# A change to a kernel

A Trainium2 kernel in Tile. Each change is traced through the code before it is run; then its result is given, and at the end why.

## The reference

~~~python
import jax, jax.numpy as jnp
from jax import lax
import numpy as np
D_MODEL = 1024
BATCH = 1
SEQ = 1024
DEPTH = 2
CHUNK = 64
N_META = 16
EPS = 1e-6
GLA_HEADS = 4
GLA_DV = D_MODEL // 2 // GLA_HEADS
GLA_DK = GLA_DV // 2
GLA_LOWRANK = 16
GLA_TAU = 16.0
FOX_DH = 64
FOX_HEADS = D_MODEL // 2 // FOX_DH
Q_BLOCK = 128
FORGET_BIAS_INIT = 4.0
D_FF = 128 * (-(-8 * D_MODEL // (3 * 128)))
CONV_W = 3
GLA_WIDTH = GLA_HEADS * GLA_DV
FOX_WIDTH = FOX_HEADS * FOX_DH
MIX_WIDTH = GLA_WIDTH + FOX_WIDTH
IN_SIZES = (GLA_HEADS * GLA_DK, GLA_HEADS * GLA_DK, GLA_WIDTH, GLA_WIDTH, GLA_LOWRANK,
            FOX_WIDTH, FOX_WIDTH, FOX_WIDTH, FOX_HEADS)
N_IN = sum(IN_SIZES)
kernel_name = "hymba_style_gla_fox_convffn_streaming"
def rms_norm(x, g):
    xf = x.astype(jnp.float32)
    y = xf * lax.rsqrt(jnp.mean(xf * xf, axis=-1, keepdims=True) + EPS)
    return (y * g.astype(jnp.float32)).astype(x.dtype)
def chunk_kv_summary(k, v, log_a):
    log_b = jnp.cumsum(log_a, axis=3)
    log_end = log_b[:, :, :, -1:, :]
    u = jnp.einsum('bhntk,bhntv->bhnkv', k * jnp.exp(log_end - log_b), v)
    return u, jnp.exp(log_end[:, :, :, 0, :])
def gla_chunk_causal(q, k, v, log_a):
    B, L, H, _ = q.shape
    dv = v.shape[-1]
    n_chunks = (L - N_META) // CHUNK
    def split(t):
        t = jnp.transpose(t.astype(jnp.float32), (0, 2, 1, 3))
        d = t.shape[-1]
        return (t[:, :, :N_META].reshape(B, H, 1, N_META, d),
                t[:, :, N_META:].reshape(B, H, n_chunks, CHUNK, d))
    q_m, q_r = split(q)
    k_m, k_r = split(k)
    v_m, v_r = split(v)
    a_m, a_r = split(log_a)
    u_m, _ = chunk_kv_summary(k_m, v_m, a_m)
    s_meta = u_m[:, :, 0]
    u_r, decay_r = chunk_kv_summary(k_r, v_r, a_r)
    def step(s, inp):
        u_c, d_c = inp
        s = d_c[..., None] * s + u_c
        return s, s
    _, states = lax.scan(step, s_meta, (jnp.moveaxis(u_r, 2, 0), jnp.moveaxis(decay_r, 2, 0)))
    states = jnp.moveaxis(states, 0, 2)
    o_m = jnp.einsum('bhtk,bhkv->bhtv', q_m[:, :, 0], s_meta)
    o_r = jnp.einsum('bhntk,bhnkv->bhntv', q_r, states).reshape(B, H, n_chunks * CHUNK, dv)
    o = jnp.concatenate([o_m, o_r], axis=2)
    return jnp.transpose(o, (0, 2, 1, 3))
def forgetting_attention(q, k, v, log_f):
    B, L, H, dh = q.shape
    n_blk = -(-L // Q_BLOCK)
    pad = n_blk * Q_BLOCK - L
    c = jnp.cumsum(log_f.astype(jnp.float32), axis=1)
    c_k = jnp.transpose(c, (0, 2, 1))
    c_q = jnp.pad(c, ((0, 0), (0, pad), (0, 0)), mode='edge')
    q_pad = jnp.pad(q.astype(jnp.float32) * dh ** -0.5, ((0, 0), (0, pad), (0, 0), (0, 0)))
    q_blocks = jnp.moveaxis(q_pad.reshape(B, n_blk, Q_BLOCK, H, dh), 1, 0)
    c_blocks = jnp.moveaxis(jnp.transpose(c_q.reshape(B, n_blk, Q_BLOCK, H), (0, 1, 3, 2)), 1, 0)
    kf = k.astype(jnp.float32)
    vf = v.astype(jnp.float32)
    key_pos = jnp.arange(L)
    def block(inp):
        q_b, c_b, start = inp
        logits = (jnp.einsum('bqhd,bkhd->bhqk', q_b, kf)
                  + c_b[..., None] - c_k[:, :, None, :])
        q_pos = start + jnp.arange(Q_BLOCK)
        logits = jnp.where(key_pos[None, :] <= q_pos[:, None], logits, -jnp.inf)
        return jnp.einsum('bhqk,bkhd->bqhd', jax.nn.softmax(logits, axis=-1), vf)
    out = lax.map(block, (q_blocks, c_blocks, jnp.arange(n_blk) * Q_BLOCK))
    out = jnp.moveaxis(out, 0, 1).reshape(B, n_blk * Q_BLOCK, H, dh)
    return out[:, :L]
def conv_ffn(x, w_up, conv_w, conv_b, w_down):
    h = x @ w_up
    L = h.shape[1]
    hp = jnp.pad(h, ((0, 0), (CONV_W - 1, 0), (0, 0)))
    hc = conv_b
    for j in range(CONV_W):
        hc = hc + hp[:, j:j + L] * conv_w[j]
    u, g = jnp.split(hc, 2, axis=-1)
    return (jax.nn.silu(g) * u) @ w_down
def setup_inputs(seed: int = 0) -> dict:
    key = jax.random.key(seed)
    ks = jax.random.split(key, 16)
    def nrm(k, shape, scale):
        return jax.random.normal(k, shape, jnp.float32) * scale
    return {
        'x': nrm(ks[0], (BATCH, SEQ, D_MODEL), 1.0),
        'meta_tokens': nrm(ks[1], (N_META, D_MODEL), 1.0),
        'attn_norm': 1.0 + nrm(ks[2], (DEPTH, D_MODEL), 0.02),
        'w_in': nrm(ks[3], (DEPTH, D_MODEL, N_IN), D_MODEL ** -0.5),
        'w_alpha_up': nrm(ks[4], (DEPTH, GLA_LOWRANK, GLA_HEADS * GLA_DK), GLA_LOWRANK ** -0.5),
        'b_alpha': nrm(ks[5], (DEPTH, GLA_HEADS * GLA_DK), 0.1),
        'b_forget': FORGET_BIAS_INIT + nrm(ks[6], (DEPTH, FOX_HEADS), 0.5),
        'gla_norm': 1.0 + nrm(ks[7], (DEPTH, GLA_WIDTH), 0.02),
        'fox_norm': 1.0 + nrm(ks[8], (DEPTH, FOX_WIDTH), 0.02),
        'w_out': nrm(ks[9], (DEPTH, MIX_WIDTH, D_MODEL), MIX_WIDTH ** -0.5),
        'ffn_norm': 1.0 + nrm(ks[10], (DEPTH, D_MODEL), 0.02),
        'w_up': nrm(ks[11], (DEPTH, D_MODEL, 2 * D_FF), D_MODEL ** -0.5),
        'conv_w': nrm(ks[12], (DEPTH, CONV_W, 2 * D_FF), CONV_W ** -0.5),
        'conv_b': nrm(ks[13], (DEPTH, 2 * D_FF), 0.02),
        'w_down': nrm(ks[14], (DEPTH, D_FF, D_MODEL), D_FF ** -0.5),
        'final_norm': 1.0 + nrm(ks[15], (D_MODEL,), 0.02),
    }
def reference(x, meta_tokens, attn_norm, w_in, w_alpha_up, b_alpha, b_forget, gla_norm,
              fox_norm, w_out, ffn_norm, w_up, conv_w, conv_b, w_down, final_norm):
    B = x.shape[0]
    meta = jnp.broadcast_to(meta_tokens[None].astype(x.dtype), (B, N_META, D_MODEL))
    h = jnp.concatenate([meta, x], axis=1)
    L = h.shape[1]
    cuts = np.cumsum(IN_SIZES)[:-1].tolist()
    for i in range(DEPTH):
        xn = rms_norm(h, attn_norm[i])
        gq, gk, gv, gr, glr, fq, fk, fv, ff = jnp.split(xn @ w_in[i], cuts, axis=-1)
        log_a = jax.nn.log_sigmoid((glr @ w_alpha_up[i] + b_alpha[i]).astype(jnp.float32)) / GLA_TAU
        o_gla = gla_chunk_causal(gq.reshape(B, L, GLA_HEADS, GLA_DK) * GLA_DK ** -0.5,
                                 gk.reshape(B, L, GLA_HEADS, GLA_DK),
                                 gv.reshape(B, L, GLA_HEADS, GLA_DV),
                                 log_a.reshape(B, L, GLA_HEADS, GLA_DK)).astype(h.dtype)
        o_gla = rms_norm(o_gla, gla_norm[i].reshape(GLA_HEADS, GLA_DV)).reshape(B, L, GLA_WIDTH)
        o_gla = o_gla * jax.nn.silu(gr)
        log_f = jax.nn.log_sigmoid((ff + b_forget[i]).astype(jnp.float32))
        o_fox = forgetting_attention(fq.reshape(B, L, FOX_HEADS, FOX_DH),
                                     fk.reshape(B, L, FOX_HEADS, FOX_DH),
                                     fv.reshape(B, L, FOX_HEADS, FOX_DH), log_f).astype(h.dtype)
        o_fox = rms_norm(o_fox, fox_norm[i].reshape(FOX_HEADS, FOX_DH)).reshape(B, L, FOX_WIDTH)
        h = h + jnp.concatenate([o_gla, o_fox], axis=-1) @ w_out[i]
        h = h + conv_ffn(rms_norm(h, ffn_norm[i]), w_up[i], conv_w[i], conv_b[i], w_down[i])
    return rms_norm(h, final_norm)[:, N_META:]
_drawn_inputs = setup_inputs
def setup_inputs(seed=0):
    import zlib
    import numpy as np
    out = dict(_drawn_inputs(seed))
    spreads = {}
    factors = {'gla_norm': 5.837,
     'fox_norm': 3.224,
     'ffn_norm': 3.241,
     'conv_b': 3.03,
     'final_norm': 2.872}
    for name, (base, spread) in spreads.items():
        noise = np.random.default_rng([zlib.crc32(name.encode()), seed]).standard_normal(out[name].shape)
        drawn = base * np.exp(spread * noise) if base else spread * noise
        out[name] = __import__('jax').numpy.asarray(drawn.astype(out[name].dtype))
    for name, factor in factors.items():
        out[name] = (out[name] * factor).astype(out[name].dtype)
    return out
~~~

## The kernel

This version passes the check below. Parts that the changes do not touch are left out, as marked.

~~~python
from contextlib import ExitStack
import numpy as np
import concourse.bass as bass
import concourse.tile as tile
from concourse import mybir
from concourse._compat import with_exitstack
from concourse.masks import make_identity
F32 = mybir.dt.float32
F32R = mybir.dt.float32r
BF16 = mybir.dt.bfloat16
AF = mybir.ActivationFunctionType
ALU = mybir.AluOpType
# ... lines 13 to 19 left out
T = META + SEQ
KD = D // 128
# ... lines 22 to 46 left out
class Slots:
# ... lines 48 to 63 left out
    def put(self, *slots):
        for s in slots:
            self.free.append(s.id)
# ... lines 67 to 97 left out
class Work:
# ... lines 99 to 103 left out
    def add(self, gen, cost):
        self.q.append(gen)
# ... lines 106 to 121 left out
class Kern:
    def __init__(self, ctx, tc, hT0, wm, wd, vec, wau, out):
# ... lines 124 to 142 left out
        self.slots.add(ctx.enter_context(tc.tile_pool(name="slots", bufs=1)), NSLOT, "s")
        dp = ctx.enter_context(tc.tile_pool(name="dr", bufs=1, space=DRAM))
        self.hd = [dp.tile([128, T], F32, name=f"hd{k}") for k in range(KD)]
        self.mixd = [dp.tile([128, T], F32, name=f"mixd{k}") for k in range(KD)]
# ... lines 147 to 150 left out
        self.later = []
# ... lines 152 to 155 left out
    def weights(self, src, slots=None, keep=None, vec=False):
# ... lines 157 to 161 left out
        for k0 in range(0, nk, 4):
# ... lines 163 to 175 left out
            for k in range(n):
                parts.append((hi[:, k, :], lo[:, k, :]))
# ... lines 178 to 190 left out
    def stream(self, tiles):
        ahead = None
        for i, (src, f) in enumerate(tiles):
            w = ahead if ahead is not None else self.weights(src)
            ahead = self.weights(tiles[i + 1][0]) if i + 1 < len(tiles) else None
            f(w)
    def mm3(self, ps, w, x, c0, n, first, last, more=False):
# ... lines 198 to 202 left out
    def flush(self):
        todo, self.later = self.later, []
        for f in todo:
            f()
    def unit(self, pp, box, src, ks, xs, c0, n, evac, feed=()):
# ... lines 208 to 212 left out
        if not box.get("ahead"):
            box["ahead"] = True
            nxt = box["work"].after(box)
            if nxt is not None and "w" not in nxt:
# ... lines 217 to 228 left out
    def add_tile(self, work, pp, src, xs, chunks, evac, ks=range(KD), w=None, feed=None, vec=False):
        box = {"src": src, "work": work, "vec": vec}
        if w is not None:
            box["w"] = w
        work.boxes.append(box)
        for j, (c0, n) in enumerate(chunks):
# ... lines 235 to 242 left out
        for (c0, n), ps in zip(chunks, pss):
            evac(ps[:, :n], c0, n)
    def inv_rms(self, out, total, y0, a, count, pin=False, view=lambda x: x):
# ... lines 246 to 253 left out
        nc.vector.scalar_tensor_tensor(out=a, in0=y0, scalar=-0.5 / count, in1=y0, op0=ALU.mult, op1=ALU.mult)
        nc.vector.scalar_tensor_tensor(out=view(a), in0=total, scalar=count * EPS, in1=view(a), op0=ALU.add, op1=ALU.mult)
        nc.vector.scalar_tensor_tensor(out=out, in0=a, scalar=1.5, in1=y0, op0=ALU.add, op1=ALU.mult)
    def rsqrt(self, out, v, y0, a, scale):
# ... lines 258 to 260 left out
        nc.vector.scalar_tensor_tensor(out=a, in0=y0, scalar=-0.5 * scale, in1=y0, op0=ALU.mult, op1=ALU.mult)
        nc.vector.tensor_tensor(out=a, in0=a, in1=v, op=ALU.mult)
        nc.vector.scalar_tensor_tensor(out=out, in0=a, scalar=1.5, in1=y0, op0=ALU.add, op1=ALU.mult)
# ... lines 264 to 267 left out
    def norm_feed(self, nm, k, h, c0, n, add=None):
        self.norm_split(nm, k, h, c0, n)
        self.norm_square(nm, h, c0, n, add)
    def norm_split(self, nm, k, h, c0, n):
        nc = self.nc
        if nm["gain"] is not None:
            xh, xl = nm["x"][k]
            nc.scalar.mul(xh[:, c0:c0 + n], h, nm["gain"](k))
            nc.vector.scalar_tensor_tensor(out=xl[:, c0:c0 + n], in0=h, scalar=nm["gain"](k),
                                           in1=xh[:, c0:c0 + n].bitcast(F32), op0=ALU.mult, op1=ALU.subtract)
    def norm_square(self, nm, h, c0, n, add=None):
# ... lines 279 to 288 left out
    def norm_scale(self, nm, pp, c0, n, tag="mm"):
        nc = self.nc
        r = nm["r"][:, c0:c0 + n]
        if c0 not in nm["done"]:
# ... lines 293 to 303 left out
    def split(self, hi, lo, src, scale=None):
        nc = self.nc
        if scale is None:
            nc.scalar.copy(hi, src)
            nc.vector.tensor_tensor(out=lo, in0=src, in1=hi.bitcast(F32), op=ALU.subtract)
        else:
            nc.scalar.mul(hi, src, scale)
            nc.vector.scalar_tensor_tensor(out=lo, in0=src, scalar=scale, in1=hi.bitcast(F32),
                                           op0=ALU.mult, op1=ALU.subtract)
# ... lines 313 to 318 left out
    def log_sigmoid(self, dst, tmp, x, b, one):
# ... lines 320 to 323 left out
        nc.vector.tensor_scalar(out=dst, in0=x, scalar1=b, scalar2=0.0, op0=ALU.add, op1=ALU.min)
        nc.vector.tensor_tensor(out=dst, in0=dst, in1=tmp, op=ALU.subtract)
    def head(self, tiles, pp, nm, feed):
# ... lines 327 to 333 left out
        for j, (c0, n) in enumerate(CH):
            for t, (src, evac) in enumerate(tiles):
                if j == 0:
                    pair = [s.get(F32R, "wl", (128, KD, 128)) for _ in range(2)] if t else None
                    held += pair or []
                    if t == 0:
                        w.append(feed["w"] if feed else self.narrow_weights(src))
                    else:
                        w.append(self.weights(src, pair))
# ... lines 343 to 365 left out
                waiting.append((evac, ps, c0, n))
# ... lines 367 to 373 left out
    def gla_products(self, lyr, p, gp, pp, nm, g):
# ... lines 375 to 381 left out
        def ev_k(ps, c0, n):
            nc.vector.tensor_tensor(out=gk[:, c0:c0 + n], in0=ps, in1=rs(c0, n), op=ALU.mult)
            if c0 + n == T:
                self.later.append(lambda: self.gla_decay(lyr, p, gp, pp, g))
        def ev_q(ps, c0, n):
            nc.vector.scalar_tensor_tensor(out=gq[:, c0:c0 + n], in0=ps, scalar=0.125, in1=rs(c0, n),
                                           op0=ALU.mult, op1=ALU.mult)
        def ev_v(hh):
            def ev(ps, c0, n):
                vt = gp.tile([128, 400], F32, tag="vt", name="vt", bufs=3)
                nc.vector.tensor_tensor(out=vt[:, :n], in0=ps, in1=rs(c0, n), op=ALU.mult)
                self.later.append(lambda: self.to_natural(pp, vt, c0, n, self.gv_store(g["gv"][hh], gvm, hh)))
# ... lines 394 to 417 left out
    def gla_decay(self, lyr, p, gp, pp, g):
# ... lines 419 to 422 left out
        for c0, n in CH:
# ... lines 424 to 428 left out
        nc.vector.tensor_tensor_scan(out=A[:], data0=self.reset[:], data1=B[:], initial=0.0,
                                     op0=ALU.mult, op1=ALU.add)
# ... lines 431 to 439 left out
        nc.vector.tensor_tensor(out=gk[:, :T], in0=gk[:, :T], in1=B[:], op=ALU.mult)
    def gla_steps(self, lyr, p, gp, pp, g, fill):
# ... lines 442 to 445 left out
        for (c0, n), (t0, t1) in zip([(0, META), (META, 384)] + CH[1:], [(0, 1), (1, 4)] + CTILES[1:]):
# ... lines 447 to 459 left out
            for j, r0, r1, c in chunks:
# ... lines 461 to 463 left out
                us.append(u)
# ... lines 465 to 470 left out
            for u, (j, r0, r1, c) in zip(us, chunks):
                Sn = gp.tile([128, 128], F32, tag="St", name="St", bufs=8)
                if c is None:
                    nc.vector.tensor_copy(Sn[:], u)
                else:
                    nc.vector.scalar_tensor_tensor(out=Sn[:], in0=S[:], scalar=dec[:, c:c + 1],
                                                   in1=u, op0=ALU.mult, op1=ALU.add)
                S = Sn
                Ss.append(Sn)
# ... lines 480 to 486 left out
            for hh in range(2):
# ... lines 488 to 492 left out
                y0 = gp.tile([128, 3], F32, tag="oy", name="oy", bufs=2)[:rows, :nt]
                a = gp.tile([128, 3], F32, tag="oa", name="oa", bufs=2)[:rows, :nt]
                self.inv_rms(y0, vv[:rows, :nt], y0, a, 128)
                on = gp.tile([128, 3, 128], F32, tag="on", name="on", bufs=2)
                nc.vector.tensor_tensor(out=on[:rows, :nt, :], in0=ps,
                                        in1=y0.unsqueeze(2).to_broadcast([rows, nt, 128]), op=ALU.mult)
                ons.append(on)
            fill(3.0)
            for hh in range(2):
                tr = pp.tile([128, 4, 128], F32, tag="tr", name="tr")
                for j in range(nt):
                    nc.tensor.transpose(tr[:, j, :rows], ons[hh][:rows, j, :], self.ident[:rows, :rows])
                og = gp.tile([128, 384], F32, tag="og", name="og", bufs=2)
                nc.scalar.mul(og[:, :n], tr[:].rearrange("p a b -> p (a b)")[:, :n],
                              self.v(lyr, V_GN, 2 * p + hh))
                nc.gpsimd.dma_start(self.ogd[2 * p + hh][:, c0:c0 + n], og[:, :n])
            fill(0.7)
        self.slots.put(gk, gq, *gv)
    def fox_products(self, lyr, p, work, sp, pp, nm, q):
        nc = self.nc
        s = self.slots
        xs = nm["x"]
        rs = lambda c0, n: nm["r"][:, c0:c0 + n]
        q["qA"] = qA = [s.get(F32R, f"qA{e}") for e in range(2)]
        q["kA"] = kA = [s.get(F32R, f"kA{e}") for e in range(2)]
        q["kL"] = kL = [s.get(F32R, f"kL{e}", first=s.lent) for e in range(2)]
        q["V"] = V = [s.get(F32R, f"V{e}", (128, 8, 2, 64)) for e in range(2)]
        q["Vm"] = Vm = self.vmp.tile([FT, 2, 2, 64], F32R, tag="Vm", name="Vm", bufs=2)
        lo, hi = slice(0, 64), slice(64, 128)
        def ev_q(ps, c0, n):
            cs = slice(c0, c0 + n)
            t = sp.tile([128, 400 if self.vt_bufs == 3 else 348], F32, tag="vt", name="qt", bufs=self.vt_bufs)[:, :n]
            nc.vector.scalar_tensor_tensor(out=t, in0=ps, scalar=-0.125, in1=rs(c0, n),
                                           op0=ALU.mult, op1=ALU.mult)
            for e, (own, oth) in enumerate(((lo, hi), (hi, lo))):
                nc.scalar.copy(qA[e][own, cs], t[own])
                nc.gpsimd.tensor_tensor(out=qA[e][oth, cs], in0=t[own], in1=qA[e][own, cs].bitcast(F32),
                                        op=ALU.subtract)
        def ev_k(ps, c0, n):
            cs = slice(c0, c0 + n)
            t = sp.tile([128, 400 if self.vt_bufs == 3 else 348], F32, tag="vt", name="kt", bufs=self.vt_bufs)[:, :n]
            nc.vector.tensor_tensor(out=t, in0=ps, in1=rs(c0, n), op=ALU.mult)
            nc.scalar.copy(kA[0][:, cs], t)
            nc.gpsimd.tensor_tensor(out=kL[0][:, cs], in0=t, in1=kA[0][:, cs].bitcast(F32), op=ALU.subtract)
            if c0 + n == T:
                for k in (kA, kL):
                    for to, x, own in ((k[1], hi, hi), (k[1], lo, hi), (k[0], hi, lo)):
                        nc.sync.dma_start(to[x, :T].bitcast(F32), k[0][own, :T].bitcast(F32))
        def natural(vt, c0, n):
            t0 = 3 * [c for c, _ in CH_FOX].index(c0)
            tr = pp.tile([128, 4, 128], F32, tag="tr", name="tr")
            for j in range(3):
                o = self.start_of(t0 + j) - c0
                nc.tensor.transpose(tr[:FT, j, :], vt[:, o:o + FT], self.ident[:])
            nt = min(3, NT - 1 - t0)
            for e in range(2):
                d = slice(64 * e, 64 * e + 64)
                self.split(V[e][:FT, t0:t0 + nt, 0, :], V[e][:FT, t0:t0 + nt, 1, :], tr[:FT, :nt, d])
                if nt < 3:
                    self.split(Vm[:, e, 0, :], Vm[:, e, 1, :], tr[:FT, 2, d])
        def ev_v(ps, c0, n):
            vt = sp.tile([128, 400 if self.vt_bufs == 3 else 348], F32, tag="vt", name="vt", bufs=self.vt_bufs)
            nc.vector.tensor_tensor(out=vt[:, :n], in0=ps, in1=rs(c0, n), op=ALU.mult)
            self.later.append(lambda: natural(vt, c0, n))
        for m, ev in ((M_FQ + p, ev_q), (M_FK + p, ev_k), (M_FV + p, ev_v)):
            self.add_tile(work, pp, self.wm[lyr, m], xs, CH_FOX, ev)
    def fox_free(self, q):
        self.slots.put(*q["qA"], *q["kA"], *q["kL"], *q["V"])
    def gr_products(self, lyr, h, work, ap, pp, nm, dst=None):
        nc = self.nc
        def ev(ps, c0, n):
            og = ap.tile([128, 348], F32, tag="gog", name="gog", bufs=2)
            nc.sync.dma_start(og[:, :n], self.ogd[h][:, c0:c0 + n])
            e = ap.tile([128, 348], F32, tag="ge", name="ge", bufs=1)
            x = ap.tile([128, 348], F32, tag="vt", name="gx", bufs=self.vt_bufs)[:, :n]
            nc.vector.tensor_tensor(out=x, in0=ps, in1=nm["r"][:, c0:c0 + n], op=ALU.mult)
            e, og = e[:, :n], og[:, :n]
            y = ap.tile([128, 348], F32, tag="gy", name="gy", bufs=1)[:, :n]
            nc.vector.tensor_scalar(out=e, in0=x, scalar1=-87.0, scalar2=None, op0=ALU.max)
            nc.scalar.activation(e, e, AF.Exp, scale=-1.0)
# ... lines 573 to 584 stand in the diff
        return FT if i else FIRST
    @staticmethod
    def start_of(i):
        return FIRST + FT * (i - 1) if i else 0
    def fox_scores(self, e, i, q, cb, den, ap, pp):
        nc = self.nc
        rows = self.rows_of(i)
        kend = self.start_of(i) + rows
        qs = slice(kend - rows, kend)
        m = ap.tile([128, 3], F32, tag="m", name="m", bufs=4)
        Ps = []
        for c0, n in SCORES:
            if c0 >= kend:
                break
            k1 = min(c0 + n, kend)
            n = k1 - c0
            S = pp.tile([128, 512], F32, tag="S", name="S")
            nc.tensor.matmul(S[:rows, :n], q["qA"][e][:, qs], q["kA"][e][:, c0:k1], start=True, stop=False)
            nc.tensor.matmul(S[:rows, :n], q["qA"][e][:, qs], q["kL"][e][:, c0:k1], start=False, stop=True)
            ci = len(Ps)
            if ci == 0:
                P = ap.tile([128, LOW], F32, tag="P", name="P", bufs=P_BUFS)
            elif ci == 2:
                P = ap.tile([FT, FT], F32, tag="Ps", name="Ps", bufs=2)
            x = P[:rows, c0:k1] if ci < 2 else P[:rows, :n]
            nc.vector.tensor_tensor_reduce(out=x, in0=S[:rows, :n], in1=cb[:rows, c0:k1],
                                           scale=1.0, scalar=(BIG if ci == 0 else m[:rows, ci - 1:ci]),
                                           op0=ALU.add, op1=ALU.min, accum_out=m[:rows, ci:ci + 1])
            Ps.append(P)
        nch = len(Ps)
        low = m[:rows, nch - 1:nch]
        d2 = ap.tile([128, 2], F32, tag="d2", name="d2", bufs=2) if nch == 3 else None
        x = Ps[0][:rows, :min(kend, LOW)]
        nc.scalar.activation(x, x, AF.Exp, scale=-1.0, bias=low, accum_out=(den if nch < 3 else d2[:rows, 0:1]))
        if nch == 3:
            x = Ps[2][:rows, :rows]
            nc.scalar.activation(x, x, AF.Exp, scale=-1.0, bias=low, accum_out=d2[:rows, 1:2])
            nc.vector.tensor_tensor(out=den, in0=d2[:rows, 0:1], in1=d2[:rows, 1:2], op=ALU.add)
        return Ps
    def fox_transposes(self, i, ci, P, PT, qoff, pp):
        nc = self.nc
        rows = self.rows_of(i)
        id_ = self.ident[:rows, :rows]
        tr = pp.tile([128, 4, 128], F32, tag="S" if ci == 2 else "tr", name="tr")
        qs = slice(qoff, qoff + rows)
        if ci == 2:
            nc.tensor.transpose(tr[:FT, 0, :FT], P[:FT, :FT], id_)
            self.split(PT[2][:, 0, :], PT[2][:, 1, :], tr[:FT, 0, :FT])
            return
        nt = min(4 * ci + 4, i + 1) - 4 * ci
        for j in range(nt):
            t = 4 * ci + j
            o, w = self.start_of(t), FT if i else FIRST
            nc.tensor.transpose(tr[:w, j, :rows], P[:rows, o:o + w], id_)
        self.split(PT[ci][:w, :nt, 0, qs], PT[ci][:w, :nt, 1, qs], tr[:w, :nt, :rows])
    def fox_av(self, e, tiles, q, PT, avs, pp, part):
        nc = self.nc
        if part == 0:
            PT["av"] = pp.tile([128, 256], F32, tag="av", name="av")
        av = PT["av"]
        last = tiles[-1]
        width = FT * (len(tiles) - 1) + self.rows_of(last)
        for t in range(4 * part, min(4 * part + 4, last + 1)):
            a = 0 if t <= tiles[0] else FT
            for i in range(2):
                if t == NT - 1:
                    w, x = q["Vm"][:, e, :, :], PT[2][:, i, :]
                else:
                    r = self.rows_of(t)
                    w, x = q["V"][e][:r, t, :, :], PT[part][:r, t - 4 * part, i, a:width]
                nc.tensor.matmul(av[:, a:width], w.rearrange("p a b -> p (a b)"), x,
                                 start=(t == 0 and i == 0), stop=(t == last and i == 1))
        if last < 4 * part + 4:
            nc.scalar.copy(avs[:, e, :width], av[:, :width])
    def fox_fold(self, tiles, avs, den, ap, pp):
        nc = self.nc
        nt = len(tiles)
        rows = self.rows_of(tiles[0])
        fo = pp.tile([128, 2, 2, 2, 64], F32, tag="S", name="fo")
        for ti in range(nt):
# ... lines 665 to 674 left out
        nc.vector.scalar_tensor_tensor(out=d2, in0=den[:rows, :nt], scalar=64.0 * EPS,
                                       in1=den[:rows, :nt], op0=ALU.mult, op1=ALU.mult)
# ... lines 677 to 680 left out
        for ti in range(nt):
            nc.vector.tensor_tensor(out=f[:rows, ti], in0=f[:rows, ti],
                                    in1=y0[:, ti, :].unsqueeze(2).to_broadcast([rows, 2, 64]), op=ALU.mult)
        return f
    def fox_store(self, lyr, p, tiles, on, ap, pp, mix):
# ... lines 686 to 693 left out
        c0 = self.start_of(tiles[0])
        if mix is not None:
# ... lines 696 to 699 left out
        nc.gpsimd.dma_start(self.mixd[4 + p][:, c0:c0 + n], st[:, :n])
    def fox(self, lyr, ap, pp, qs, plan, mix3):
# ... lines 702 to 709 left out
        def at(slot, kind, f):
            due.setdefault((slot, kind), []).append(f)
# ... lines 712 to 784 left out
                                        name="avs", bufs=1)
                self.fox_av(e, tiles, q, PT, st["avs"], pp, ci)
            return f
        def fold():
            st["on"] = self.fox_fold(tiles, st["avs"], st["den"], ap, pp)
        def store():
            self.fox_store(lyr, p, tiles, st["on"], ap, pp, mix3() if p == 3 else None)
        for ci in range(PT["nch"]):
            at(n + 3, f"av{ci}", av(ci))
        if e == 1:
            at(n + 4, "fold", fold)
            at(n + 6, "store", store)
    def attention(self, lyr, nm, hsrc, chunks, feed):
        tc, nc, s = self.tc, self.nc, self.slots
        with tc.tile_pool(name=f"aps{lyr}", bufs=2, space=PSUM, reuse_waits="tile") as pp2, \
                tc.tile_pool(name=f"aps1{lyr}", bufs=1, space=PSUM, reuse_waits="tile") as pp1, \
                tc.tile_pool(name=f"vm{lyr}", bufs=2, reuse_waits="tile") as self.vmp:
            pp = PsumTags({"mm": (pp2, "mm", 2), "S": (pp1, "S", 5), "tr": (pp1, "S", 5), "av": (pp1, "av", 1)})
            qs = [{} for _ in range(4)]
            self.vt_bufs = 3
            with tc.tile_pool(name=f"gla{lyr}", bufs=1, reuse_waits="tile") as gp:
                nm["tp"] = gp
                fd = feed(self.wm[lyr, M_REM])
                self.reset = gp.tile([128, T], BF16, name="reset")
                nc.gpsimd.memset(self.reset[:], 1.0)
                nc.gpsimd.memset(self.reset[:, 0:1], 0.0)
                nc.gpsimd.memset(self.reset[:, META:T].rearrange("p (c t) -> p c t", t=64)[:, :, 0:1], 0.0)
                wau = gp.tile([32, 256], F32, name="wraw")
                nc.gpsimd.memset(wau[:], 0.0)
                nc.gpsimd.dma_start(wau[0:16], self.wau_d[:, lyr, :])
                self.wau = gp.tile([96, 256], F32R, name="wau")
                self.stack(self.wau, wau[:], 64, 32)
                rem = gp.tile([96, T], F32R, tag="rem", name="rem")
                lc = gp.tile([128, T], F32, tag="A", name="lc")
                ls = gp.tile([128, T], F32, tag="B", name="ls")
                lr = slice(32, 40)
                def ev_rem(ps, c0, n):
                    r = self.norm_scale(nm, pp, c0, n)
                    t = gp.tile([40, 400], F32, tag="rt", name="rt", bufs=2)[:, :n]
                    nc.scalar.copy(t, ps[64:104])
                    nc.vector.tensor_tensor(out=t, in0=ps[0:40], in1=t, op=ALU.add)
                    nc.vector.tensor_tensor(out=t, in0=t, in1=r[0:40], op=ALU.mult)
                    self.stack(rem[:, c0:c0 + n], t[0:32], 32, 64)
                    self.log_sigmoid(ls[lr, c0:c0 + n], lc[lr, c0:c0 + n], t[lr],
                                     self.v(lyr, V_BF, 0, lr), self.ones[lr, 0:1])
                    if c0 + n == T:
                        nc.vector.tensor_tensor_scan(out=lc[lr, :], data0=self.ones[lr, 0:1].to_broadcast([8, T]),
                                                     data1=ls[lr, :], initial=0.0, op0=ALU.mult, op1=ALU.add)
                        nc.gpsimd.dma_start(self.cd[:], lc[lr, :])
                work = Work()
                add = lambda tiles: [self.add_tile(work, pp, src, nm["x"], CH, ev) for src, ev in tiles]
                g = [{"rem": rem}, {"rem": rem}]
                tiles = [(self.wm[lyr, M_REM], ev_rem)] + self.gla_products(lyr, 0, gp, pp, nm, g[0])
                self.head(tiles[:3], pp, nm, fd)
                self.wp.stream = True
                if fd:
                    fd["end"]()
                add(tiles[3:])
                work.drain()
                self.flush()
                add(self.gla_products(lyr, 1, gp, pp, nm, g[1]))
                self.gla_steps(lyr, 0, gp, pp, g[0], lambda us: work.run(us * 1.6))
                work.drain()
                self.flush()
                self.fox_products(lyr, 0, work, gp, pp, nm, qs[0])
                self.gla_steps(lyr, 1, gp, pp, g[1], lambda us: work.run(us * 1.3))
                work.drain()
                self.flush()
            self.att, self.vt_bufs = True, 2
            with tc.tile_pool(name=f"att{lyr}", bufs=2, reuse_waits="tile") as ap, \
                    tc.tile_pool(name=f"lent{lyr}", bufs=1, reuse_waits="tile") as lp:
                s.lent = s.add(lp, 2, f"a{lyr}_")
                box = {}
                KORD = (4, 5, 0, 1, 2, 3, 6)
                def plan(p):
                    w = Work()
                    if p < 0:
                        return w
                    if p < 3:
                        self.fox_products(lyr, p + 1, w, ap, pp, nm, qs[p + 1])
# ... lines 865 to 872 stand in the diff
                        for c0, n in reversed(CH):
                            nc.gpsimd.dma_start(land[6][:, c0:c0 + n], self.mixd[6][:, c0:c0 + n])
                        for x in nm["x"]:
                            s.put(*x)
                        s.put(nm["r"])
                        mix = box["mix"] = [(s.get(F32R, f"mh{k}"), s.get(F32R, f"ml{k}")) for k in range(KD)]
                        hT = box["hT"] = land + [s.get(F32, "h7")]
                        ready = self.weights(self.wm[lyr, M_WO], vec=True)
                        def split(j):
                            c0, n = CH[j]
                            def one(k):
                                self.split(mix[k][0][:, c0:c0 + n], mix[k][1][:, c0:c0 + n], land[k][:, c0:c0 + n])
                            def residual():
                                for m in range(NSPLIT):
                                    nc.gpsimd.dma_start(hT[m][:, c0:c0 + n], hsrc[m][:, c0:c0 + n])
                            return [lambda k=k: one(k) for k in KORD] + [residual]
                        for m in range(NSPLIT):
                            def ev(ps, c0, n, m=m):
                                h = hT[m][:, c0:c0 + n]
                                nc.vector.tensor_tensor(out=h, in0=ps, in1=h, op=ALU.add)
                            first = {} if m else {"w": ready, "feed": {j: split(2 - j) for j in range(3)}}
                            self.add_tile(w, pp, self.wm[lyr, M_WO + m], mix, chunks[::-1], ev, ks=KORD, vec=True, **first)
                    return w
                self.fox(lyr, ap, pp, qs, plan, lambda: box["mix"][KD - 1])
            for m in range(NSPLIT, KD):
                nc.sync.dma_start(box["hT"][m][:, chunks[0][0]:T], hsrc[m][:, chunks[0][0]:T])
                s.drop(s.lent)
                s.lent = []
        self.att = False
        return box["mix"], box["hT"]
    def up_operand(self, lyr, j, p, fw, raws, odd):
        if j == 2 and p in (1, 2):
            src = fw.tile([128, 4, 128], F32, tag="raw2", name="raw2")
            self.nc.sync.dma_start(src[:], self.wm[lyr, M_UP + 4][:, 4 * p - 4:4 * p, :])
            return self.up_split(src, fw, odd)
        return self.block_operand(self.wm[lyr, M_UP + 2 * j], self.wm[lyr, M_UP + 2 * j + 1], 4, j, p, fw, raws, odd, j < N_DMA_SUM)
    def block_operand(self, u, g, nk, j, p, fw, raws, odd, by_dma=False):
        nc = self.nc
        if j not in raws:
            q = raws[j] = {}
            for name, src, k0, own in (("A11", u, 0, True), ("A21", g, 0, False), ("A22", g, nk, False), ("A12", u, nk, True)):
                q[name] = self.wp.tile([128, 4, 128], F32, tag="raw", name="raw", bufs=4) if own else \
                    fw.tile([128, 4, 128], F32, tag="raw2", name="raw2")
                nc.sync.dma_start(q[name][:, :nk, :], src[:, k0:k0 + nk, :])
            if by_dma:
                q["S1"] = fw.tile([128, 4, 128], F32, tag="raw2", name="raw2")
                nc.sync.dma_start(q["S1"][:], g[:, 0:4, :])
                nc.gpsimd.dma_start(q["S1"][:], g[:, 4:8, :], accum_op=ALU.add)
        q = raws[j]
        def combine(out, a, b, op):
            if out not in q:
                q[out] = fw.tile([128, 4, 128], F32, tag="raw2", name="raw2")
            nc.vector.tensor_tensor(out=q[out][:, :nk, :], in0=q[a][:, :nk, :], in1=q[b][:, :nk, :], op=op)
        if p == 6:
            if "S1" not in q:
                combine("S1", "A21", "A22", ALU.add)
            combine("S2", "S1", "A11", ALU.subtract)
        elif p == 7:
            combine("A21", "A11", "A21", ALU.subtract)
        elif p == 3:
            combine("A12", "A12", "S2", ALU.subtract)
        src = q[{1: "A11", 2: "A12", 3: "A12", 4: "A22", 5: "S1", 6: "S2", 7: "A21"}[p]]
        return self.up_split(src, fw, odd, nk)
    def up_split(self, src, fw, odd, nk=4):
        nc = self.nc
        pool, x = (fw, "2") if odd else (self.wp, "")
        hi = pool.tile([128, 4, 128], F32R, tag="hi" + x, name="hi", bufs=3)
        lo = pool.tile([128, 4, 128], F32R, tag="lo" + x, name="lo", bufs=3)
        nc.scalar.copy(hi[:, :nk, :], src[:, :nk, :])
        nc.vector.tensor_tensor(out=lo[:, :nk, :], in0=src[:, :nk, :], in1=hi[:, :nk, :].bitcast(F32), op=ALU.subtract)
        return [(hi[:, k, :], lo[:, k, :]) for k in range(nk)]
    def ffn_up(self, lyr, mix, hT, pp, fw, halves, o0, during_last):
        nc, s = self.nc, self.slots
        W = halves[2]
        n = W // 2
        sl = [slice(c, c + W) for c in halves[:2]]
        gain = lambda k: self.v(lyr, V_FN, k)
        bank2 = lambda name, i: pp.tile([128, 2, 512], F32, tag=f"p{i}", name=name, bufs=1)
        used = lambda ps: ps[:, :, :n]
        two = lambda ap: ap.rearrange("p (a b) -> p a b", b=n)
# ... lines 953 to 973 left out
        def ensure(i):
            while len(ops) < min(i + AHEAD + 1, len(seq)):
                ops.append(self.up_operand(lyr, *seq[len(ops)], fw, raws, len(ops) % 2))
# ... lines 977 to 987 left out
        def first_operand(k):
            h = hT[k][:, sl[0]]
            nc.vector.scalar_tensor_tensor(out=h, in0=h, scalar=gain(k), in1=acc[:, sl[0]], op0=ALU.mult, op1=ALU.mult)
# ... lines 991 to 997 left out
        def wout(i, h):
            m = orders[h][i]
            k0 = KD - 1 if m < NSPLIT else 0
            def f(w):
# ... lines 1002 to 1031 left out
                else:
                    nc.vector.scalar_tensor_tensor(out=two(diff(m - 4)), in0=y, scalar=gain(m), in1=two(half(gt, m % 2)),
                                                   op0=ALU.mult, op1=ALU.subtract)
# ... lines 1035 to 1066 left out
        def make_t2():
            operand(6)
            for k in range(4):
                x, y = diff(k), lowk[k][:, t0]
                nc.vector.tensor_tensor(out=x, in0=x, in1=acc[:, t1], op=ALU.mult)
# ... lines 1072 to 1084 left out
        def make_t1():
            operand(5)
            for k in range(4):
                x, y = highk[k][:, t1], lowk[k][:, t0]
                nc.vector.scalar_tensor_tensor(out=x, in0=x, scalar=gain(4 + k), in1=acc[:, t1], op0=ALU.mult, op1=ALU.mult)
# ... lines 1090 to 1097 left out
        before = {1: second_half, 2: make_t2, 7: make_t3, 8: make_n4, 10: make_t1, 12: make_b22}
        st = {}
        def conv(hb, idx):
# ... lines 1101 to 1103 left out
            for i in (1, 0):
                a = max(o0, 2 - i)
                o = t[:, a:T]
                nc.vector.scalar_tensor_tensor(out=o, in0=hb[:, a - 2 + i:T - 2 + i], scalar=cw(i), in1=o,
                                               op0=ALU.mult, op1=ALU.add)
            s.put(hb)
            return t
        def evacuate(j, p):
# ... lines 1112 to 1128 left out
            elif p == 3:
# ... lines 1130 to 1136 left out
                nc.vector.tensor_tensor(out=uo, in0=uo, in1=go, op=ALU.mult)
# ... lines 1138 to 1162 left out
    def prepare(self, halves, acts, X):
# ... lines 1164 to 1187 left out
        def fetch():
            if loads:
                ahead.append(loads.pop(0)[1]())
        def use():
            return ahead.pop(0)
        for kind, g0, ng in GROUPS + (("r",) + LAST,):
# ... lines 1194 to 1207 left out
            for k0 in range(0, nk, 2):
                m = min(2, nk - k0)
                def put(p, src):
# ... lines 1211 to 1214 left out
                    X[g0][p].append(([hi, lo] if m == 2 else [hi], h, l))
# ... lines 1216 to 1251 left out
    def down_blocks(self, lyr, g0, ng, X, pp, fw, halves, after):
# ... lines 1253 to 1263 left out
        def ensure(i):
            while len(ops) < min(i + 1, len(seq)):
                j, p = seq[len(ops)]
                ops.append(self.block_operand(wd(2 * j), wd(2 * j + 1), nk, j, p, fw, raws, len(ops) % 2))
# ... lines 1268 to 1316 left out
    def ffn_down(self, lyr, pp, fw, halves, acts, X, ids):
# ... lines 1318 to 1322 left out
        def load_residual():
            for k in range(KD):
                hT.append(s.get(F32, f"h{k}", first=ids))
# ... lines 1326 to 1359 left out
        for kind, g0, ng in GROUPS:
            if kind == "s":
                parts.append((g0, ng))
                continue
            if not parts or not isinstance(parts[-1], list):
                parts.append([])
            parts[-1] += [(kind, g0, ng, m) for m in range(KD)]
        def fetch(tiles):
            if len(ahead) < len(tiles):
                _, g0, ng, m = tiles[len(ahead)]
                ahead.append(self.weights(self.wd[lyr, m][:, g0:g0 + ng, :]))
# ... lines 1371 to 1399 left out
    def down_last(self, lyr, hT, pp, dchunks, acts, at_end, es):
# ... lines 1401 to 1403 left out
        for m in range(KD):
# ... lines 1405 to 1407 left out
            w.append(self.weights(self.wd[lyr, m][:, g0:g0 + ng, :], [x[:, m % 2, :, :] for x in pair]))
        nxt = at_end()
        a = [acts[j] for j in range(g0, g0 + ng)]
        final = nxt["gain"] is None
        scalings = []
        for c0, n in dchunks:
# ... lines 1414 to 1435 left out
    def last_chunk(self, nm, hT, w, a, pp, c0, n, before, scalings):
# ... lines 1437 to 1441 left out
        for m in range(KD):
# ... lines 1443 to 1449 left out
            else:
                late.append(nm["tp"].tile([128, 256], F32, tag="sql", name="sql", bufs=4)[:, :n])
# ... lines 1452 to 1471 left out
    def final(self, nm, src, c0, n):
        nc = self.nc
        def one(k):
            t = self.slots.get(F32, "ot")
            self.tc.keep_in_program_order(nc.vector.scalar_tensor_tensor(
                out=t[:, :n], in0=src[k], scalar=self.vec[:, V_FIN + k:V_FIN + k + 1],
                in1=nm["r"][:, c0:c0 + n], op0=ALU.mult, op1=ALU.mult))
# ... lines 1479 to 1481 left out
    def run(self):
        tc, nc, s = self.tc, self.nc, self.slots
        nm = self.norm_begin(None, lambda k: self.v(0, V_AN, k))
        def feed(src):
            land = [s.get(F32, "hin") for _ in range(KD)]
            part = lambda j, k: (land[k][:, CH[j][0]:sum(CH[j])], *CH[j])
            def load(j):
                c0, n = CH[j]
                for k in range(KD):
                    nc.sync.dma_start(land[k][:, c0:c0 + n], self.hT0[k, :, c0:c0 + n])
            w = self.narrow_weights(src)
            return {"w": w, "load": load,
                    "split": lambda j: [self.norm_split(nm, k, *part(j, k)) for k in range(KD)],
                    "square": lambda j: [self.norm_square(nm, *part(j, k)) for k in range(KD)],
                    "end": lambda: s.put(*land)}
        hsrc = [self.hT0[k] for k in range(KD)]
        for lyr in range(DEPTH):
# ... lines 1499 to 1507 left out
            with tc.tile_pool(name=f"ffn{lyr}", bufs=1, reuse_waits="tile") as fp, \
# ... lines 1509 to 1515 left out
                with tc.tile_pool(name=f"dps{lyr}", bufs=8, space=PSUM, reuse_waits="tile") as pp, \
                        tc.tile_pool(name=f"down{lyr}", bufs=1, reuse_waits="tile") as dp:
# ... lines 1518 to 1557 left out
def kernel(**inputs):
# ... lines 1559 to 1563 left out
    for name, a in layout(**{k: np.asarray(v) for k, v in inputs.items()}).items():
        a = np.ascontiguousarray(a)
        arrays[f"in_{name}_dram"] = a
        args.append(nc.dram_tensor(f"in_{name}_dram", a.shape, mybir.dt.from_np(a.dtype), kind="ExternalInput").ap())
    for i, (shape, dtype) in enumerate(_OUTS):
        dt = mybir.dt.from_np(np.dtype(dtype))
        args.append(nc.dram_tensor(f"out_{i}_dram", shape, dt, kind="ExternalOutput").ap())
# ... lines 1571 to 1575 left out
~~~

## The check

Each version is built for the chip and then run in the instruction-level simulator with its race detector on. The run must end, and the outputs must be finite and agree with the reference within bounds. A version can fail by a data race, a semaphore race, a deadlock, NaN or inf, wrong values, a read of memory that it has not written, or a refusal by the build. The simulator fills memory that was never written with NaN and refuses most reads of bytes that still belong to an earlier tile. Tile gives a tile its slot at its first write; tiles of one tag take their slots in the order in which the code first writes them, while other ready work may be reordered; a deadlock over slots is found when the kernel is built. The race detector takes semaphore waits and drains, with what follows from them, as order. Queue order serves between TensorE's matmuls and transposes, except in the row-tile case below; on another engine it does not order a compute instruction's write after an earlier compute instruction's read, whatever the distance. It also counts as data races, when nothing orders them, two engines on one PSUM bank and 32-partition quadrant, reads included; two matmuls from different row tiles of one tiling mode into one bank and quadrant; and two Pool instructions in which different Q7 cores both read or both write the same 16 partitions, the cores being counted from each operand's start partition. A wait on an engine's compute instruction covers its earlier compute instructions. Most reads of SBUF or PSUM bytes last written under another tensor's name are refused, padding included.

## Change 1, to the kernel above

~~~diff
--- before.py
+++ after.py
@@ -573,12 +573,14 @@
             nc.scalar.activation(y, e, AF.Ln, bias=self.ones[:, 0:1])
             nc.scalar.activation(y, y, AF.Exp, scale=-1.0)
             nc.vector.tensor_tensor(out=og, in0=x, in1=og, op=ALU.mult)
-            nc.vector.scalar_tensor_tensor(out=e, in0=e, scalar=1.0, in1=y, op0=ALU.add, op1=ALU.mult)
-            nc.vector.scalar_tensor_tensor(out=y, in0=e, scalar=-2.0, in1=y, op0=ALU.add, op1=ALU.mult)
-            to = e if dst is None else dst[:, c0:c0 + n]
-            nc.vector.scalar_tensor_tensor(out=to, in0=y, scalar=-1.0, in1=og, op0=ALU.mult, op1=ALU.mult)
-            if dst is None:
-                nc.gpsimd.dma_start(self.mixd[h][:, c0:c0 + n], e)
+            def refine():
+                nc.vector.scalar_tensor_tensor(out=e, in0=e, scalar=1.0, in1=y, op0=ALU.add, op1=ALU.mult)
+                nc.vector.scalar_tensor_tensor(out=y, in0=e, scalar=-2.0, in1=y, op0=ALU.add, op1=ALU.mult)
+                to = x if dst is None else dst[:, c0:c0 + n]
+                nc.vector.scalar_tensor_tensor(out=to, in0=y, scalar=-1.0, in1=og, op0=ALU.mult, op1=ALU.mult)
+                if dst is None:
+                    nc.gpsimd.dma_start(self.mixd[h][:, c0:c0 + n], x)
+            self.later.append(refine)
         self.add_tile(work, pp, self.wm[lyr, M_GR + h], nm["x"], CH_FOX if dst is None else CH_FOX[::-1], ev)
     @staticmethod
     def rows_of(i):
@@ -865,8 +867,9 @@
                         self.gr_products(lyr, p, w, ap, pp, nm)
                     elif p == 3:
                         land = box["land"] = [s.get(F32, f"h{k}") for k in range(KD - 1)]
-                        for k in (4, 5, 0, 1, 2):
+                        for k in (4, 5, 0, 1):
                             nc.gpsimd.dma_start(land[k][:, :T], self.mixd[k][:])
+                        self.later.append(lambda: nc.gpsimd.dma_start(land[2][:, :T], self.mixd[2][:]))
                         self.gr_products(lyr, 3, w, ap, pp, nm, land[3])
                     elif p == 4:
                         land = box["land"]
~~~

### Trace

1. The diff by hunk.
 - `gr_products.ev`: the last three vector operations and the store move into a closure `refine`, appended to `self.later`. Tiles touched: `e` (tag `ge`, bufs 1), `y` (`gy`, bufs 1), `og` (`gog`, bufs 2), `x` (`vt`, `vt_bufs` = 2 in attention).
 - Same hunk: with `dst is None` the result goes to `x` instead of `e`, and the store to `self.mixd[h]` reads `x`.
 - `plan(3)`: the load of `self.mixd[2]` into `land[2]` leaves the loop and becomes a lambda in `self.later`. Loads for 4, 5, 0, 1 stay. No PSUM bank, shape or hand-written semaphore changes.

2. Closure capture. Does `refine` see the right chunk? `e, og, y, x, c0, n` are locals of one call of `ev`, and each call makes new ones. `e, og = e[:, :n], og[:, :n]` runs before the closure is built, and `refine` assigns only `to`, so `e` and `y` stay captured names. `dst` and `h` belong to the `gr_products` call. In `plan(3)`, `land` is a local of that invocation; the assignment in the `p == 4` branch belongs to another invocation. Both captures are correct.

3. Arithmetic. Before: `e=(e+1)*y`, `y=(e-2)*y`, result `-y*og`, where `og` already holds `x*og`. After: the same three expressions with the same scalars, only the destination differs. `x` has served its last use as input in `out=og, in0=x, in1=og`. Values are identical. Operands are `[128, n]` F32 SBUF tiles at partition 0, and the vector engine may write `x` as it may write `e`.

4. Write of `x` after reads of `x` on the same engine. Queue order does not cover a write after a read, so does anything? The earlier readers are `tensor_scalar(out=e, in0=x)` and `tensor_tensor(out=og, in0=x, in1=og)`. The third operation of `refine` reads `og`, which the second reader wrote, so it must wait on that instruction, and a wait on it covers the earlier reader too. The Trainium skill says, for the Vector engine, that a same-engine read after write needs a semaphore wait; Tile generates it from the `og` dependency. The write into `x` is therefore ordered after both reads.

5. The store from `x`. It reads bytes written by the third operation under `x`'s own tile, columns `0:n`, and Tile tracks that as a write then a DMA read. The slot of `x` is released only after this DMA, so a later `vt` tile that takes this slot waits for it. Uninitialised columns are not read, since `x` is sliced to `:n`.

6. The one-slot tags. Chunk j leaves `ge` and `gy` alive until `refine(j)`; `ev(j+1)` first writes new `ge` and `gy` tiles. Can the slot wait close a cycle? `flush` takes the list and runs it; the call inside `unit` stands in the omitted lines. The printed use fits a flush ahead of the evacuation: `ev_v` defers its transposes so that they follow the next unit's matmuls, and a flush after the evacuation would run its own entry at once. In either of these two placements `refine(j)` is written before `ev(j+1)`. In neither does `refine(j)` need anything from chunk j+1: its inputs are `e, y, og` of chunk j, all produced already. The Tile rule that other ready work may be reordered also allows `refine(j)` past a blocked first write. No cycle appears from the printed lines.

7. The `vt` tag, two slots, with run order in plan p < 3: three q chunks, three k chunks, three v chunks, then three gr chunks. First gr chunk: `vt` of the last v chunk may be pending in `natural`, `gx` takes the other slot. The next unit's flush runs `natural`, queued before anything from gr. Middle gr chunk: `gx(0)` is pending, its `refine` is in the same list and is flushed before `gx(1)` is evacuated. Last gr chunk: `refine` stays in `later` until the first unit of the next plan, ahead of its `ev_q`. At most two live, so the tag suffices.

8. `mixd[2]` in DRAM. Its last chunk is now stored by `refine`, possibly still pending when `plan(3)` runs. An immediate load would have been written ahead of that store. The lambda is appended behind it; `todo` runs in list order, so the store is written first, and the DRAM tile dependency makes the load wait for it. If the list was flushed earlier, the store precedes the load anyway. Could a unit of plan 2 still be unrun when `plan(3)` is called? The scheduling of plans is in omitted lines, but the version above loaded `mixd[2]` right there, and the deferral moves the load only later. `mixd[0]` and `mixd[1]`: their last `refine` is flushed by the first units of plans 1 and 2. `mixd[4]`, `mixd[5]` come from `fox_store` and are not touched.

9. `land[2]` readers. It is read by `split` in plan 4, under the name obtained in plan 3. Between lie the three units of `gr_products(3)`, each a flush opportunity; the load is written well before. Its slot has one buffer and takes its place at this first write.

10. `land[3]` with `dst` set. `CH_FOX[::-1]` is used. From `FIRST + FT*(i-1)` and the 348 column tile, FT = 116 and FIRST = 1040 - 8·116 = 112, so chunks are (692,348), (344,348), (0,344), the last one's `refine` pending into plan 4. Plan 4 feeds `split(2)`, then `split(1)`, then `split(0)`. `gla_steps` uses (16,384) for the rest of the first `CH` chunk, so `CH[0]` is (0,400) and the later two start at 400 or beyond. Does `split(2)` or `split(1)` read columns 0 to 343? No; only `split(0)` does, attached to the third chunk of the first tile, behind the flushes of the earlier units. Even one feed step early leaves room. `residual` then overwrites `hT[3]`, in order after `split(0)`.

11. Resources given back early. Plan 4 puts `nm["x"]` and `nm["r"]` back; `refine` reads neither, since `nm["r"]` is used only in the first operation of `ev`. The pool `ap` closes after `self.fox`, and plan 4's units flush the last `refine` before that. No tile is used after its pool.

12. Weighing. Riskiest is the read of `mixd[2]` against its now deferred last store; it is closed by appending the load to the same list, which `flush` runs in order. Second is `ge`/`gy` with one buffer, closed by the flush lying ahead of the evacuation, though that line is unprinted. No certain fault is found; the forecast is a pass, with slot deadlock the leftover chance.

Verdict before the run: it passes the check (chance of passing: 83 in 100).

### Result

The version passed the check.

## Why change 1 passed

A near version produced NaN or inf:

~~~text
NonfiniteError: mixd2_92 has 44544 nan elements, 33.46153846153846%
~~~

From that version to this one:

~~~diff
--- before.py
+++ after.py
@@ -868,6 +868,7 @@
                     elif p == 3:
                         land = box["land"] = [s.get(F32, f"h{k}") for k in range(KD - 1)]
-                        for k in (4, 5, 0, 1, 2):
+                        for k in (4, 5, 0, 1):
                             nc.gpsimd.dma_start(land[k][:, :T], self.mixd[k][:])
+                        self.later.append(lambda: nc.gpsimd.dma_start(land[2][:, :T], self.mixd[2][:]))
                         self.gr_products(lyr, 3, w, ap, pp, nm, land[3])
                     elif p == 4:
~~~

The place most likely to break is the last chunk of `mixd[2]`. The change puts its store inside `refine`, and `self.later.append(refine)` leaves that closure pending when `plan(3)` runs. An immediate load of `self.mixd[2]` is then written ahead of the store, so in the first layer Tile sees no earlier write of that chunk for it to wait on.

The line that prevents this is `self.later.append(lambda: nc.gpsimd.dma_start(land[2][:, :T], self.mixd[2][:]))`. `flush` runs `todo` in list order, so the store comes first and the load depends on it.

The near version kept 2 in the immediate loop. Its message counts 44544 NaN elements in `mixd2_92`. That is 128 · 348, one full-size chunk, and 348/1040 is the printed 33.46 %. With plan 2 using `CH_FOX` in forward order, the missing chunk is likely (692, 348); the message names no columns.

The kernel before the change had the same immediate load. It was protected because `ev` issued its store at once instead of deferring it.

The deciding rule comes from the code: a dependency follows the order in which instructions are written, and `later` moves that order.

On a chip. No chip run of this version is shown, and a pass in the simulator leaves that open.

The trace in hindsight. The forecast was right. Step 8 decided it: the load joins the list behind the pending `refine`. One detail of step 7 is false: after plan 2 the next plan's first unit is a chunk of `gr_products(3)`, which has no `ev_q`; its count of two live `vt` tiles does not change. The chunk bounds of step 10 recount: 1040 − 8·116 = 112, and 112 + 2·116 = 344.

Steps 6, 7, 9, 10 and 11 lean on the left-out call of `flush` in `unit`, and step 8 on the left-out scheduling of plans. The pass settles the doubt over a slot deadlock on `ge` and `gy` for the build. The near run confirms that exactly one chunk's store was still unwritten at `plan(3)`.

To carry over. When a change defers a store into a callback list, look for every load of that DRAM tile written before the list is flushed, and check that it is deferred behind the store in the same list.
